# A change to a kernel

A Trainium2 kernel in raw Bass. Each change is traced through the code before it is run; then its result is given, and at the end why.

## The inputs

From the reference program:

~~~python
D_MODEL = 1024
BATCH = 1
SEQ = 512
DEPTH = 2
CHUNK = 64
EPS = 1e-6
PLE_DIM = 256
D_FF = 2816
FFN_RES = 0.5
N_EVEN = (DEPTH + 1) // 2
N_ODD = DEPTH // 2
GLA_HEADS = 4
GLA_V = D_MODEL // 2
GLA_DV = GLA_V // GLA_HEADS
GLA_QK = GLA_V // 2
GLA_DK = GLA_QK // GLA_HEADS
GLA_RANK = 16
GLA_GATE_TEMP = 16.0
LRU_WIDTH = D_MODEL // 2
LRU_BLOCKS = 8
LRU_BW = LRU_WIDTH // LRU_BLOCKS
CONV_W = 4
LRU_C = 8.0
MIX0_SPLITS = [int(c) for c in np.cumsum([GLA_QK, GLA_QK, GLA_V, GLA_V, GLA_RANK, LRU_WIDTH])]
MIX0_COLS = 2 * GLA_QK + 2 * GLA_V + GLA_RANK + 2 * LRU_WIDTH
MIX0_OUT = GLA_V + LRU_WIDTH
HG_DK = 128
HG_HEADS = D_MODEL // HG_DK
HG_DV = 128
HG_K = HG_HEADS * HG_DK
HG_V = HG_HEADS * HG_DV
MIX1_SPLITS = [HG_K, 2 * HG_K, 2 * HG_K + HG_V]
MIX1_COLS = 2 * HG_K + 2 * HG_V
MLA_HEADS = 8
QK_NOPE_DIM = 64
QK_ROPE_DIM = 32
V_HEAD_DIM = 64
Q_LORA_RANK = 256
KV_LORA_RANK = 128
QK_HEAD_DIM = QK_NOPE_DIM + QK_ROPE_DIM
D_ATTN = MLA_HEADS * V_HEAD_DIM
def setup_inputs(seed=0):
    out = dict(first_inputs(seed))
    for name, value in second_inputs(seed + 1).items():
        if name != "x":
            out[name + "_2"] = value
    return out
def setup_inputs(seed=0):
    import zlib
    import numpy as np
    out = dict(_drawn_inputs(seed))
    spreads = {}
    factors = {'ple_norm': 4.833,
     'gla_gate_bias': 3.187,
     'gla_head_norm': 2.734,
     'lru_conv_b': 2.976,
     'lru_ba': 8.0,
     'lru_bx': 8.0,
     'hgrn_lb_logits': 8.0,
     'hgrn_head_norm': 2.746,
     'norm2_w_2': 2.731,
     'b_ada_2': 3.376,
     'q_a_norm_w_2': 8.0,
     'kv_a_norm_w_2': 8.0,
     'q_nope_norm_w_2': 8.0,
     'q_pe_norm_w_2': 8.0,
     'k_nope_norm_w_2': 8.0,
     'k_pe_norm_w_2': 8.0,
     'conv_b_2': 8.0,
     'd_skip_2': 3.068,
     'ssd_norm_w_2': 4.032}
    for name, (base, spread) in spreads.items():
        noise = np.random.default_rng([zlib.crc32(name.encode()), seed]).standard_normal(out[name].shape)
        drawn = base * np.exp(spread * noise) if base else spread * noise
        out[name] = __import__('jax').numpy.asarray(drawn.astype(out[name].dtype))
    for name, factor in factors.items():
        out[name] = (out[name] * factor).astype(out[name].dtype)
    return out
~~~

## The kernel

This version passes the check below. Parts that the changes do not touch are left out, as marked.

~~~python
import numpy as np
from contextlib import ExitStack
import concourse.bass as bass
from concourse import mybir
F32 = mybir.dt.float32
F32R = mybir.dt.float32r
I32 = mybir.dt.int32
ALU = mybir.AluOpType
ACT = mybir.ActivationFunctionType
AX = mybir.AxisListType
MUL, ADD, SUB, MAX, MIN = ALU.mult, ALU.add, ALU.subtract, ALU.max, ALU.min
D, S, NF, FT, EPS = 1024, 512, 2816, 22, 1e-6
# ... lines 13 to 34 left out
class Engine:
    def __init__(self, e):
        self.e, self.seen, self.prev, self.side = e, {}, None, []
    def wait_ge(self, sig, key):
        if self.e is None:
            return
        v = sig.value[key]
        if self.seen.get(sig.sem.name, 0) < v:
            self.seen[sig.sem.name] = v
            self.e.wait_ge(sig.sem, v)
# ... lines 45 to 49 left out
    def dma(self, dst, src):
        return self.issue(lambda e: e.dma_start(dst, src))
    def beside(self, chain):
        self.side.append(chain)
        return chain
    def advance(self):
        for c in list(self.side):
            if next(c, 0) == 0 and c in self.side:
                self.side.remove(c)
    def finish(self, chain):
        while chain in self.side:
            self.advance()
class Scalar(Engine):
    def f(self, out, in_, func, **kw):
        return self.issue(lambda e: e.activation(out, in_, func, **kw))
class Vector(Engine):
    def tt(self, out, a, b, op):
        return self.issue(lambda e: e.tensor_tensor(out, a, b, op))
    def ts(self, out, a, s1, op0, s2=None, op1=None):
        if op1 is None:
            return self.issue(lambda e: e.tensor_scalar(out, a, s1, None, op0))
        return self.issue(lambda e: e.tensor_scalar(out, a, s1, s2, op0, op1))
    def stt(self, out, a, s, b, op0, op1):
        return self.issue(lambda e: e.scalar_tensor_tensor(out=out, in0=a, scalar=s, in1=b, op0=op0, op1=op1))
    def copy(self, out, a):
        return self.issue(lambda e: e.tensor_copy(out, a))
    def recip(self, out, a):
        return self.issue(lambda e: e.reciprocal(out, a))
    def scan(self, out, m, a):
        return self.issue(lambda e: e.tensor_tensor_scan(out, m, a, 0.0, MUL, ADD))
    def rmin(self, out, a):
        return self.issue(lambda e: e.tensor_reduce(out, a, AX.X, MIN))
    def rsum(self, out, a):
        return self.issue(lambda e: e.tensor_reduce(out, a, AX.X, ADD))
    def turn_squares(self, out, a):
        return self.issue(lambda e: e.transpose(out, a))
    def set(self, out, v):
        return self.issue(lambda e: e.memset(out, v))
    def select(self, out, pattern, base, mult, op, fill):
        return self.issue(lambda e: e.affine_select(out=out, in_=out, compare_op=op, fill=fill, base=base,
                                                    pattern=pattern, channel_multiplier=mult))
class Tensor(Engine):
    def mm(self, out, l, r, start=True, stop=True):
        return self.issue(lambda e: e.matmul(out, l, r, start=start, stop=stop, skip_group_check=True))
    def tr(self, out, in_, ident):
        return self.issue(lambda e: e.transpose(out, in_, ident))
    def three(self, out, hi, lo, a_h, a_l, start, stop):
        self.mm(out, lo, a_h, start, False)
        self.mm(out, hi, a_l, False, False)
        return self.mm(out, hi, a_h, False, stop)
INS = ['x', 'p', 'ffn_norm', 'ffn_w1', 'ffn_w3', 'ffn_w2', 'mix_norm', 'ple_norm', 'ple_proj', 'ple_gate',
       'final_norm', 'm0_w_in', 'gla_gate_up', 'gla_gate_bias', 'gla_head_norm', 'lru_conv_w', 'lru_conv_b',
       'lru_wa', 'lru_ba', 'lru_wx', 'lru_bx', 'lru_lambda', 'm0_w_out', 'm1_w_in', 'hgrn_lb_logits',
       'hgrn_head_norm', 'm1_w_out', 'c_2', 'positions_2', 'norm1_w_2', 'norm2_w_2', 'w_ada_2', 'b_ada_2',
       'w_in_2', 'q_a_norm_w_2', 'w_q_up_2', 'kv_a_norm_w_2', 'w_kv_up_2', 'q_nope_norm_w_2',
       'q_pe_norm_w_2', 'k_nope_norm_w_2', 'k_pe_norm_w_2', 'conv_w_2', 'conv_b_2', 'dt_bias_2', 'a_log_2',
       'd_skip_2', 'ssd_norm_w_2', 'w_out_2', 'w_gate_up_2', 'w_down_2', 'inv_freq']
STAGES = [("ffn", 0, 0), ("mix0",), ("ffn", 0, 1), ("ple", 0), ("ffn", 1, 0), ("mix1",), ("ffn", 1, 1),
          ("ple", 1), ("final",), ("mix2", 0), ("ffn2", 0), ("mix2", 1), ("ffn2", 1)]
NEXT = dict(zip(STAGES, [*STAGES[1:], None]))
BEFORE = dict(zip(STAGES[1:], STAGES))
SHIFTED = {3: (0, 1, 2), 4: (3, 4, 5), 5: (6, 7)}
ADDED = {2: (0,), 3: (1, 2), 4: (3,), 5: (4, 5), 6: (6,)}
ADDED_LATE = {2: (0,), 3: (1, 2), 4: (3,), 5: (4,), 6: (5,)}
DEFERRED = ("ffn", "mix0", "mix1", "ple")
FIRST = {"ffn": [("w1", 0), ("w1", 1), ("w3", 0)], "ffn2": [("w1", 0), ("w1", 1)], "mix0": [("lr", 0), ("k", 0), ("k", 1)],
# ... lines 116 to 125 stand in the diff
BETWEEN = [("xb", 4), ("xb", 5), ("xb", 6), ("xb", 7), ("z", 2), ("z", 3)]
TURNED = [(0,), (1,), (2,), (3,), (4, 5), (6, 7), (), ()]
def parts_of(s):
    if WOVEN[s]:
        return (range(0, 7), ((0, 8), (8, 6))), (range(7, 11), ((14, 8),))
    return (range(0, 11), ((0, 8), (8, 8), (16, 6))),
def rounds(s):
    left = None
    def rest():
        yield "part", *left, 3
        yield "part", *left, 2
        yield "joined", *left, 0
    for js, ks in parts_of(s):
        for j in js:
            for w in ("w1", "w3"):
                if (w, j) in WOVEN[s]:
                    for p in PARTS:
                        yield "part", w, j, p
                    if left:
                        yield from rest()
                    yield "part", w, j, 7
                    yield "joined", w, j, 1
                    left = w, j
                    continue
                yield "run", w, 2 * j, 0
                if left:
                    yield from rest()
                    left = None
                    yield "run", w, 2 * j + 1, 0
                    yield "post", w, 2 * j, 0
                else:
                    yield "post", w, 2 * j, 0
                    yield "run", w, 2 * j + 1, 0
                yield "post", w, 2 * j + 1, 0
        for m in range(4):
            for k in ks:
                for a in range(2):
                    yield "out", k, 2 * m + a, (k == ks[0]) + 2 * (k == ks[-1]) + 4 * (ks[-1][0] + ks[-1][1] == FT)
                    if left:
                        yield from rest()
                        left = None
def build(nc, I, out):
    with ExitStack() as ctx:
        off = [nc.sbuf_base + (-nc.sbuf_base) % 64]
        def place(name, shape, dt, o):
            return nc.alloc_sbuf_tensor_at(name, shape, dt, offset=o)
        def sb(name, shape, dt=F32, alias=None):
            n = 4 * int(np.prod(shape[1:]))
            o = off[0] if alias is None else alias
            if alias is None:
                off[0] += n + (-n) % 32
            return place(name, shape, dt, o), o
        x, _ = sb("x", [128, 8, S])
        hh, o_h = sb("hh", [128, 8, S], F32R)
        hl, o_l = sb("hl", [128, 8, S], F32R)
        sp, _ = sb("sp", [128, 16, S], F32, o_h)
        ar, o_a = sb("ar", [128, 2 * FT, S])
        uh, _ = sb("uh", [128, FT, S], F32R, o_a)
        ul, _ = sb("ul", [128, FT, S], F32R, o_a + FT * S * 4)
        ch, _ = sb("ch", [128, 8, S], F32R, o_a)
        cl, _ = sb("cl", [128, 8, S], F32R, o_a + 8 * S * 4)
        raw = [sb(f"raw{i}", [128, 2048])[0] for i in range(RAW)]
        wh = [sb(f"wh{i}", [128, 1024], F32R)[0] for i in range(SUBS)]
        wl = [sb(f"wl{i}", [128, 1024], F32R)[0] for i in range(SUBS)]
        VT, _ = sb("VT", [128, 3 * 128])
        identr, _ = sb("ident", [128, 128], F32R)
        ident = identr[:, :].bitcast(F32)
        ones, _ = sb("ones", [128, 128])
        quarter, _ = sb("quarter", [128, 128])
        above, _ = sb("above", [128, 128], F32R)
        turns, _ = sb("turns", [128, 2, 4, 16])
        rowv, _ = sb("rowv", [128, 144])
        R, _ = sb("R", [128, S])
        sq = [sb(f"sq{i}", [128, S])[0] for i in range(2)]
        acc, _ = sb("acc", [128, S])
# ... lines 201 to 203 left out
        adab, _ = sb("ada", [128, 512])
        adaq, _ = sb("adaq", [128, 64])
        mod, _ = sb("mod", [128, 96])
        G, _ = sb("G", [128, 8])
        small, _ = sb("small", [128, 160])
# ... lines 209 to 240 left out
        hi_part, squared, curved = signal("hi_part"), signal("squared"), signal("curved")
# ... lines 242 to 245 left out
        def chunk(key, names, kt, width, pieces, parts):
            n = len(chunks)
            chunks.append((kt, width, pieces))
            for i, (nm, pt) in enumerate(zip(names, parts)):
                c, w, t0, tn = pt if len(pt) == 4 else (*pt, 0, kt)
                G_of[(key, *nm)] = n_mm[0]
                order.append(("mm", n_mm[0], n, c, w, t0, tn))
# ... lines 253 to 265 left out
        def plan_ada(n):
            for _ in range(n):
# ... lines 268 to 270 left out
                chunks.append((8, 256, [(0, I['w_ada_2'][l][:, c * 256:c * 256 + 256])]))
                order.append(("ada", i, n))
                tail[n] = (ada_summed, i)
                ada_at.append(n_mm[0])
                if i % 8 == 7:
                    ada_due[max(n_mm[0] + 1, 5)] = i
        def plan_ffn(key, w1, w3, w2):
            at = {}
            for what, w, i, p in rounds(key):
                j = i if what in ("part", "joined") else i // 2
                if what in ("part", "run", "out"):
                    if (w, j) not in at:
                        at[w, j] = len(chunks)
                        kt, move = 8, (w1 if w == "w1" else w3)[:, 256 * j:256 * j + 256] if what != "out" else None
                        if what == "out":
                            kt, move = w[1], w2[128 * w[0]:128 * (w[0] + w[1]), 256 * j:256 * j + 256]
                        chunks.append((kt, 256, [(0, move)]))
                    n = at[w, j]
                    tail[n] = (lo_split, n_mm[0])
                    if what == "part":
                        G_of[(key, w, j, "part", p)] = n_mm[0]
                        part_of[n_mm[0]] = key, w, j, p
                        order.append(("mm", n_mm[0], n, p, 0, 0, 0))
                    else:
                        G_of[(key, "w2", w[0], i) if what == "out" else (key, w, i)] = n_mm[0]
                        order.append(("mm", n_mm[0], n, 128 * (i % 2), 128, 0, chunks[n][0]))
                    n_mm[0] += 1
                plan_ada(ADA_AFTER[key].get((what, w, i), 0))
        for st in STAGES:
            if st[0] == "ffn":
# ... lines 301 to 335 left out
            elif st[0] == "ffn2":
# ... lines 337 to 341 left out
        def raw_view(n):
            kt, width, _ = chunks[n]
            return raw[n % RAW][:, 0:kt * width].rearrange("p (t n) -> p t n", t=kt)
        room, before, halves, filled = {}, {}, [0], {}
# ... lines 346 to 357 left out
        for g, (s, w, j, p) in part_of.items():
# ... lines 359 to 362 left out
        for o in order:
            if o[0] == "ada":
                lo_order.append((max(due[last], 2), last, 1, o))
            else:
                last = o[1]
                lo_order.append((due[last], last, 0, o))
        for g, (s, w, j, p) in part_of.items():
            at_part = {c: due[G_of[(s, w, j, "part", c)]] for c in (1, 3, 4, 5)}
            if p == 1:
                lo_order.append((due[g], g, 1, ("mix", 7, part_of[g], shape[g][0])))
            elif p == 4:
                lo_order.append((due[g] + 1, -3, 0, ("mix", 6, part_of[g], shape[g][0])))
                lo_order.append((due[g] + 1, -1, 0, ("mix", 5, part_of[g], shape[g][0])))
            elif p == 3:
                late = at_part[3] - 2 <= at_part[5]
                lo_order.append((max(at_part[3] - 2, at_part[5]), g if late else -2, 1, ("mix", 3, part_of[g], shape[g][0])))
# ... lines 379 to 396 left out
        woven_at = {}
        for st in STAGES:
            for i, (w, j) in enumerate(sorted(WOVEN.get(st, ()), key=lambda c: (c[1], c[0]))):
                woven_at[st, w, j] = i
        def first_of(s):
            return min(g for k, g in G_of.items() if k[0] == s)
        def h_end(s):
            names = {"ffn": ("w3", 21), "ffn2": ("w3", 21), "mix0": ("xg", 3), "mix1": ("g", 7), "ple": ("gate", 7), "mix2": ("z", 3)}
# ... lines 405 to 410 left out
        for l in range(2):
            shift_of[G_of[(("ffn2", l), "w1", 0)]] = (("ffn2", l), 0)
            for q in range(4):
                shift_of[G_of[(("mix2", l), "T", q)]] = (("mix2", l), 4 * (q // 2))
        def end_of(s):
            return max(g for k, g in G_of.items() if k[0] == s)
        vec_at, vec_moves, vec_rows = {}, [], [0, 128, 256]
        def vec(name, tile, src=None, n=None, pieces=None):
# ... lines 419 to 421 left out
            for dst, s in pieces or [((0, n, 0, 128), src)]:
                vec_moves.append((tile, V[p + dst[0]:p + dst[1], tile, dst[2]:dst[3]], s))
# ... lines 424 to 459 left out
        def u_high(s, t):
            return uh[:, t - 14 if WOVEN[s] and t > 13 else t, :]
        def u_low(s, t):
            return ul[:, t if not WOVEN[s] or t > 13 else low_slot[t], :]
# ... lines 464 to 477 left out
        def apart():
            for _ in range(4):
                yield 1
        bank_of = {}
        class Banks:
            def __init__(self, pe):
                self.pe, self.turn, self.held, self.kept = pe, 0, set(), {}
            def take(self, key, hold=False, freed=None):
                while self.turn % 8 in self.held:
# ... lines 487 to 504 left out
        def left_of(key):
            return (left(key), key)
        def pe_program(e):
# ... lines 508 to 516 left out
            def weights(g, k=4):
# ... lines 518 to 520 left out
                hi, lo, _ = split_views(g)
# ... lines 522 to 525 left out
            def freed(s, name):
                if name[0] == "out":
                    return (x_new, (s, name[1]))
                if s[0] in ("ffn", "ffn2") and name[0] == "w3":
                    return (worked, (s, "gv", name[1]))
            def begin(s, names, ah, al, key, ks=range(8)):
                for _ in slices_of(s, names, ah, al, key, ks):
                    pass
            def slices_of(s, names, ah, al, key, ks):
                bs = []
                for k in ks:
                    a_h, a_l = tile(ah, k), tile(al, k)
                    for i, n in enumerate(names):
                        g = G_of[(s, *n)]
                        if i == len(bs):
                            step(g)
                            begun.add(g)
                            bs.append(banks.take((s, *n), True, freed(s, n)))
# ... lines 544 to 647 left out
            def opened(s, names):
                gs = [G_of[(s, *n)] for n in names]
                bs = []
                for g, n in zip(gs, names):
                    step(g)
                    begun.add(g)
                    bs.append(banks.take((s, *n), True, freed(s, n)))
# ... lines 655 to 673 left out
            def enter(s):
# ... lines 675 to 677 left out
                if s[0] in DEFERRED:
# ... lines 679 to 687 left out
                    if s == STAGES[0]:
# ... lines 689 to 691 left out
                        product(s, ("w3", 1), hh, hl, (s, "h"), True)
                        begun.add(G_of[(s, "w3", 1)])
# ... lines 694 to 710 left out
            def output():
                for t in range(8):
                    while t not in shown:
# ... lines 714 to 723 left out
            def woven_part(s, w, j, p):
# ... lines 725 to 728 left out
                elif p == 4:
                    banks.take((s, "Y", w, j), True)
                b = ps((s, "X" if p in (1, 6, 7) else "Y", w, j))
# ... lines 732 to 753 left out
                elif p == 2:
                    banks.drop((s, "Y", w, j))
            def out_run(s, nxt, k0, kt, t, p):
# ... lines 757 to 771 left out
                if p & 6 == 6 and nxt is None:
                    shown.append(t)
            def emptied_by(s, p, t):
                return (worked, (s, "turned", p & 4, t)) if s[0] == "ffn" else (x_new, (s, t)) if p & 4 else (worked, (s, "first", t))
            def ffn(s, nxt):
                chain = None
                for what, w, i, p in rounds(s):
                    if what == "run":
                        product(s, (w, i), hh, hl, (s, "h"))
                    elif what == "part":
                        woven_part(s, w, i, p)
                    elif what == "out":
# ... lines 784 to 831 left out
            def mix0(s, nxt):
# ... lines 833 to 841 left out
                def decay():
# ... lines 843 to 847 left out
                    for _ in range(6):
# ... lines 849 to 932 left out
            def mix1(s, nxt):
# ... lines 934 to 936 left out
                def decay(g):
                    for _ in range(11):
                        yield 1
                dec = []
                for t in range(8):
                    product(s, ("z", t), hh, hl, h)
                    if t % 4 == 3:
                        dec.append(pe.beside(decay(t // 4)))
# ... lines 945 to 1018 left out
            def mix2(s, nxt):
# ... lines 1020 to 1278 left out
                for _ in slices:
                    pass
                out_product(s, nxt, False, mixed_h, mixed_l)
            def constants():
# ... lines 1283 to 1288 left out
                for _ in range(6):
# ... lines 1290 to 1301 left out
            for _ in range(4):
# ... lines 1303 to 1314 left out
            for _ in range(14):
# ... lines 1316 to 1319 left out
            for i, s in enumerate(STAGES):
                if i == 1:
                    pe.finish(con)
                {"ffn": ffn, "ffn2": ffn, "mix0": mix0, "mix1": mix1, "mix2": mix2, "ple": ple, "final": final}[s[0]](s, NEXT[s])
        def act_program(e):
# ... lines 1325 to 1327 left out
            def step(g):
                while at[0] < len(hi_order) and due[hi_order[at[0]]] <= g:
                    i = hi_order[at[0]]
                    at[0] += 1
                    hi, _, src = split_views(i)
# ... lines 1333 to 1365 left out
            def norm_tile(s, t):
                name, i = {"ffn": lambda: ("ffn_norm", 16 * s[1] + 8 * s[2]), "mix0": lambda: ("mix_norm", 0),
# ... lines 1368 to 1395 left out
            def modulated(s, sh, t):
# ... lines 1397 to 1402 left out
                else:
                    act.wait_ge(*((formed, (s, "h0", t)) if t < 7 else (used, G_of[(s, "w1", 1)])))
# ... lines 1405 to 1413 left out
            def enter(s):
# ... lines 1415 to 1417 left out
                if s[0] in DEFERRED:
                    begin(s, names[:2])
                    if s == STAGES[0]:
                        step(1)
                        next(con)
                        product(s, "w3", 1)
                        begun.add(G_of[(s, "w3", 1)])
# ... lines 1425 to 1432 left out
                        for c in range(2):
                            act.wait_ge(formed, (s, "pt", c))
                            act.f(ch[:, c, :], ps((s, "pt", c))[:, :], ACT.Copy).then_inc(hi_part, (s, "p", c))
                    product(s, *names[2])
                    begun.add(G_of[(s, *names[2])])
                    act.wait_ge(formed, ("al", s))
                    act.f(R[:, :], ps(("al", s))[:, :], ACT.Copy).then_inc(left(("al", s)), ("al", s))
                    return
                if s[0] == "mix2":
                    entered(s)
                    return
                begin(s, names)
                for t in range(8):
                    if t == 5:
                        step(G_of[(s, "w1", 1)])
                    modulated(s, 3, t)
                act.f(R[:, :], ps(("al", s))[:, :], ACT.Copy).then_inc(left(("al", s)), ("al", s))
            def output():
                bufs = [T1[0], T1[1], T3[0], T3[1], sq[0], sq[1], acc, R]
                for t in range(8):
                    while t not in shown:
                        yield 1
                    if t < 6:
                        yield 1
                    if t == 7:
                        act.wait_ge(formed, ("res", "half"))
                        key = ("res", "half")
                        act.f(bufs[t][:, 0:256], ps(key)[:, 0:256], ACT.Copy).then_inc(left(key), key)
                    elif t % 2 or t == 6:
                        act.wait_ge(formed, ("res", t))
                        act.f(bufs[t][:, :], ps(("res", t))[:, :], ACT.Copy).then_inc(left(("res", t)), ("res", t))
            shown = []
            def gated(s, w, t):
                a = t % 2
                if w == "w3":
                    act.wait_ge(worked, (s, "gv", t))
                    act.f(u_high(s, t), T3[a][:, :], ACT.Copy).then_inc(hi_part, (s, "u", t))
                elif (w, t // 2) in WOVEN[s]:
                    if s[0] == "ffn":
                        act.wait_ge(worked, (s, "gate", t))
                    else:
                        act.wait_ge(*((worked, (s, "odd", w, t // 2)) if a else left_of((s, "Y", w, t // 2))))
                    act.f(T1[a][:, :], T1[a][:, :], ACT.Silu).then_inc(curved, (s, "g", t))
                elif s[0] == "ffn":
                    act.wait_ge(*left_of((s, "w1", t)))
                    act.f(T1[a][:, :], T1[a][:, :], ACT.Silu).then_inc(curved, (s, "g", t))
                elif t < 2:
                    act.wait_ge(*left_of((s, "w1", t)))
                    act.wait_ge(*left_of((s, "c")))
                    act.f(T1[a][:, :], T1[a][:, :], ACT.Silu, bias=t8[4][:, a:a + 1]).then_inc(curved, (s, "g", t))
                else:
                    act.wait_ge(used, G_of[(s, "w1", t)])
                    act.wait_ge(worked, (s, "gv", t - 2))
                    act.f(T1[a][:, :], ps((s, "w1", t))[:, :], ACT.Silu).then_inc(left((s, "w1", t)), (s, "w1", t))
            def differences(s):
                for _ in range(1 if s[0] == "ffn" else 4):
                    yield 1
                for some in ((0, 2), (1, 3)):
                    for c in some:
                        act.wait_ge(worked, (s, "diff", c))
                        act.f(diff_h[:, c, :, :], diff[:, c, :, :], ACT.Copy).then_inc(hi_part, (s, "diff", c))
                    yield 1
            def woven_part(s, w, j, p):
                g = G_of[(s, w, j, "part", p)]
                step(g)
                act.advance()
                pq = sq[woven_at[s, w, j] % 2]
                b = ps((s, "X", w, j))
                if p == 1:
                    act.wait_ge(used, g)
                    act.f(pq[:, 0:256], b[:, 0:256], ACT.Copy).then_inc(curved, (s, "p1", w, j))
                elif p == 6:
                    act.wait_ge(used, g)
                    act.f(pq[:, 256:S], b[:, 0:256], ACT.Copy).then_inc(curved, (s, "p16", w, j))
                elif p == 7:
                    act.wait_ge(used, g)
                    act.f(acc[:, 0:256], b[:, 0:256], ACT.Copy).then_inc(left((s, "X", w, j)), (s, "X", w, j))
            def ffn(s, nxt):
                if WOVEN[s]:
                    act.beside(differences(s))
                chain, later = None, []
                for what, w, i, p in rounds(s):
                    if what == "run":
                        product(s, w, i)
# ... lines 1517 to 1535 stand in the diff
                                shown.append(i)
                enter(nxt)
                if nxt is None:
                    act.finish(chain)
            def out_product(s, nxt, rest=False):
                if not rest:
                    begin(s, [("out", 0), ("out", 1)])
                for t in range(8):
                    product(s, "out", t)
                    if t == 0:
                        step(G_of[(s, "out", 1)])
                    after(nxt, t)
                enter(nxt)
            def ple(s, nxt):
                added = ADDED_LATE if nxt[0] == "final" else ADDED
                normed = norm_tile if nxt[0] in DEFERRED else gained
                for k in range(8):
                    product(s, "gate", k)
                    if k == 7:
                        for t in range(2):
                            normed(nxt, t)
                    act.wait_ge(*left_of((s, "gate", k)))
                    act.f(A(16 + k), T3[k % 2][:, :], ACT.Sigmoid).then_inc(curved, (s, "g", k))
                    for t in added.get(k, ()):
                        squares(nxt, t)
                normed(nxt, 2)
                if nxt[0] == "final":
                    squares(nxt, 6)
                    normed(nxt, 3)
                    squares(nxt, 7)
                else:
                    squares(nxt, 7)
                    normed(nxt, 3)
                if nxt[0] == "final":
                    step(G_of[(normed_by(nxt), "T", 0)])
                for t in range(4, 8):
                    normed(nxt, t)
                enter(nxt)
            def final(s, nxt):
                entered(nxt)
                act.wait_ge(formed, ("al", s))
                act.f(R[:, :], ps(("al", s))[:, :], ACT.Copy).then_inc(left(("al", s)), ("al", s))
            def part(key, src, dst):
                act.f(dst, src, ACT.Copy).then_inc(hi_part, key)
            def mix0(s, nxt):
                Gc = sm[:, 0:16].rearrange("p (j c) -> p j c", j=2)
                kdt = A(8, 2).rearrange("p a n -> p (a n)").rearrange("p (b n) -> p b n", b=4)
                bufs = [T1[0], T1[1], T3[0], T3[1]]
                for n in (("lr", 0), ("k", 0), ("k", 1)):
                    product(s, *n)
                def decay():
                    w2 = A(0, 2)
                    for j in range(2):
                        act.wait_ge(formed, (s, "gate", j))
                        act.f(A(j), ps((s, "gate", j))[:, :], ACT.Abs, bias=col("gla_gate_bias", j)).then_inc(curved, (s, "abs", j))
                    yield 1
                    act.own()
                    act.f(w2, w2, ACT.Exp, scale=-1.0).then_inc(curved, (s, "exp"))
                    act.own()
                    act.f(w2, w2, ACT.Ln, bias=1.0).then_inc(curved, (s, "ln"))
                    yield 1
                    yield 1
                    for j in range(2):
                        act.wait_ge(worked, (s, "scan", 1))
                        act.f(Gc[:, j, :], A(16 + j).rearrange("p (c n) -> p c n", n=64)[:, :, 63], ACT.Exp,
                              scale=1 / 16).then_inc(curved, (s, "gc", j))
# ... lines 1602 to 1700 left out
            def mix1(s, nxt):
# ... lines 1702 to 1739 left out
                for t in range(8):
                    product(s, "z", t)
                    if t % 4 == 3:
                        dec.append(act.beside(decay(t // 4)))
# ... lines 1744 to 2047 left out
            def split(g, half):
                hi, _, src, key = slices(g, half)
# ... lines 2050 to 2073 left out
            for i, s in enumerate(STAGES):
                if i == 1:
                    act.finish(con)
                {"ffn": ffn, "ffn2": ffn, "mix0": mix0, "mix1": mix1, "mix2": mix2, "ple": ple, "final": final}[s[0]](s, NEXT[s])
        def dve_program(e):
# ... lines 2079 to 2082 left out
            def shifted(g, some=None):
                s, first = shift_of[g]
                n, _, _, t0, tn = shape[g]
                w, rows, o = (256, some, 24) if s[0] == "ffn2" else (424, range(t0, t0 + tn), 0)
                src = raw_view(n)
                dve.wait_ge(raw_in[n % RAW], n)
                for t in rows:
                    k = first + t
                    shift = mod[:, 48 * s[1] + o + k:48 * s[1] + o + k + 1]
                    if k == 0:
                        dve.wait_ge(*left_of(("ada", 47 if s[1] else 23)))
                        if s[0] == "ffn2":
                            dve.wait_ge(formed, (("mix2", s[1]), "row"))
                        elif s[1]:
                            dve.wait_ge(formed, (("ffn2", 0), "c"))
# ... lines 2098 to 2102 left out
            def chunk_turned():
                i = unturned.pop()
# ... lines 2105 to 2110 left out
            def step(g):
                waiting = list(unturned)
# ... lines 2113 to 2115 left out
            def mixed_weights(dst, chunk, n):
                s, w, j, _ = chunk
# ... lines 2118 to 2128 left out
            def split_ahead(g):
# ... lines 2130 to 2138 left out
                while at[0] < len(lo_order) and lo_order[at[0]][0] <= g:
# ... lines 2140 to 2147 left out
                    else:
                        _, i, n = o
# ... lines 2150 to 2165 left out
                        unturned.append(i)
# ... lines 2167 to 2196 left out
            def norm_tile(s, t):
                name, i = {"ffn": lambda: ("ffn_norm", 16 * s[1] + 8 * s[2]), "mix0": lambda: ("mix_norm", 0),
# ... lines 2199 to 2263 left out
            def enter(s):
# ... lines 2265 to 2267 left out
                if s[0] in DEFERRED:
# ... lines 2269 to 2286 left out
                    if s == STAGES[0]:
                        product(s, "w3", 1)
                        begun.add(G_of[(s, "w3", 1)])
# ... lines 2290 to 2298 left out
                step(G_of[(s, "w1", 1)])
                dve.wait_ge(formed, (s, "c"))
                dve.rsum(t8[4][:, 0:2], ps((s, "c"))[:, 0:256].rearrange("p (a n) -> p a n", a=2)).then_inc(left((s, "c")), (s, "c"))
            def output():
                bufs = [T1[0], T1[1], T3[0], T3[1], sq[0], sq[1], acc, R]
                for t in range(8):
                    while t not in shown:
# ... lines 2306 to 2316 left out
            def silu_done(s, t):
                plain = s[0] == "ffn2" and t > 1 and ("w1", t // 2) not in WOVEN[s]
                dve.wait_ge(*(left_of((s, "w1", t)) if plain else (curved, (s, "g", t))))
# ... lines 2320 to 2322 left out
            def run_done(s, w, t):
                a = t % 2
                if w == "w1":
                    if s[0] == "ffn" or t < 2:
                        dve.wait_ge(used, G_of[(s, "w1", t)])
                        dve.wait_ge(*left_of(("al", s)))
                        dve.tt(T1[a][:, :], ps((s, "w1", t))[:, :], R[:, :], MUL).then_inc(left((s, "w1", t)), (s, "w1", t))
                    return
                dve.wait_ge(used, G_of[(s, "w3", t)])
# ... lines 2332 to 2334 left out
                dve.tt(T3[a][:, :], ps((s, "w3", t))[:, :], T1[a][:, :], MUL).then_inc(worked, (s, "gv", t))
                low_gated(s, t)
            def joined(s, w, j, a):
                t = 2 * j + a
                to = (T1 if w == "w1" else T3)[a][:, :]
                y = ps((s, "Y", w, j))
                dve.wait_ge(*((worked, (s, "gv", t - 2)) if w == "w1" else (lo_part, (s, "u", t - 2))))
# ... lines 2342 to 2345 left out
                else:
                    dve.wait_ge(used, G_of[(s, w, j, "part", 2)])
                    dve.wait_ge(curved, (s, "p16", w, j))
                    dve.tt(to, y[:, :], sq[woven_at[s, w, j] % 2][:, :], ADD).then_inc(left((s, "Y", w, j)), (s, "Y", w, j))
            def gated(s, w, t):
                to = (T1 if w == "w1" else T3)[t % 2][:, :]
                done = (worked, (s, "odd", w, t // 2)) if t % 2 else left_of((s, "Y", w, t // 2))
                dve.wait_ge(*done)
                if w == "w1":
                    dve.tt(to, to, R[:, :], MUL).then_inc(worked, (s, "gate", t))
                else:
                    silu_done(s, t)
                    dve.tt(to, to, T1[t % 2][:, :], MUL).then_inc(worked, (s, "gv", t))
            def differences(s):
                if s[0] == "ffn2":
# ... lines 2361 to 2378 left out
                yield 1
                for some in ((0, 2), (1, 3)):
                    for c in some:
                        dve.wait_ge(worked, (s, "diff", 3))
                        dve.wait_ge(hi_part, (s, "diff", c))
                        dve.tt(diff_l[:, c, :, :], diff[:, c, :, :], diff_h[:, c, :, :].bitcast(F32), SUB).then_inc(lo_part, (s, "diff", c))
                    yield 1
            def added(s, nxt, t, p):
                dve.wait_ge(used, end_run(s, t, p))
                b = ps((s, "o", p & 4, t))
                key = (x_new, (s, t)) if p & 4 else (worked, (s, "first", t))
                if s[0] == "ffn":
                    dve.tt(T1[t % 2][:, :], b[:, :], R[:, :], MUL).then_inc(worked, (s, "turned", p & 4, t))
                    x_free(s, t)
                    dve.own()
                    dve.stt(x[:, t, :], T1[t % 2][:, :], 0.5, x[:, t, :], MUL, ADD).then_inc(*key)
                    return
                x_free(s, t)
                f = mod[:, 48 * s[1] + 40 + t:48 * s[1] + 41 + t]
                if not p & 4 or nxt or t < 7:
                    dve.stt(x[:, t, :], b[:, :], f, x[:, t, :], MUL, ADD).then_inc(*key)
                    return
                dve.stt(x[:, t, 0:256], b[:, 0:256], f, x[:, t, 0:256], MUL, ADD).then_inc(x_new, (s, "half"))
                dve.stt(x[:, t, 256:S], b[:, 256:S], f, x[:, t, 256:S], MUL, ADD).then_inc(*key)
            def end_run(s, t, p):
                return G_of[(s, "w2", parts_of(s)[-1 if p & 4 else 0][1][-1][0], t)]
            def out_run(s, nxt, k0, kt, t, p):
                step(G_of[(s, "w2", k0, t)])
                dve.advance()
                if p & 4 and nxt and nxt[0] == "mix2":
                    for q in {(2, 0, 1): (0,), (3, 0, 0): (1, 2), (3, 0, 1): (3,)}.get((t // 2, 0 if k0 in (14, 16) else k0, t % 2), ()):
                        shifted(G_of[(nxt, "T", q)])
            def ffn(s, nxt):
                if WOVEN[s]:
                    token = dve.beside(differences(s))
                    if s[0] == "ffn":
                        next(token)
                        next(token)
                chain, later = None, []
                def settle():
                    for c in list(later):
                        c[0] -= 1
                        if c[0] == 0:
                            later.remove(c)
                            if c[1] == "low":
                                low_gated(s, c[2])
                            else:
                                gated(s, *c[1:])
                                if c[1] == "w3":
                                    later.append([2, "low", c[2]])
                for what, w, i, p in rounds(s):
                    if what == "run":
                        product(s, w, i)
                    elif what == "part":
                        step(G_of[(s, w, i, "part", p)])
                        dve.advance()
                    if what in ("part", "post"):
                        settle()
                    if what == "post":
                        run_done(s, w, i)
                    elif what == "joined":
                        joined(s, w, i, p)
                        if w == "w3" or s[0] == "ffn":
                            later.append([1, w, 2 * i + p])
                    elif what == "out":
                        if p & 5 == 5 and i == 0:
                            if nxt is None:
# ... lines 2446 to 2455 stand in the diff
                            after(nxt, i)
                            if nxt is None:
                                shown.append(i)
                enter(nxt)
                if nxt is None:
                    dve.finish(chain)
            def out_product(s, nxt, gate=None, rest=False):
                if nxt[0] == "ffn2":
                    gains(nxt, "norm2", 4).then_inc(worked, (nxt, "G"))
                if not rest:
                    begin(s, [("out", 0), ("out", 1)])
                for t in range(8):
                    product(s, "out", t)
                    dve.wait_ge(used, G_of[(s, "out", t)])
                    x_free(s, t)
                    b = ps((s, "out", t))
                    if gate:
                        dve.stt(x[:, t, :], b[:, :], gate(t), x[:, t, :], MUL, ADD).then_inc(x_new, (s, t))
                    else:
                        dve.tt(x[:, t, :], b[:, :], x[:, t, :], ADD).then_inc(x_new, (s, t))
                    if t == 0:
                        step(G_of[(s, "out", 1)])
                    after(nxt, t)
                    if nxt[0] == "ffn2" and t in SHIFTED:
                        shifted(G_of[(nxt, "w1", 0)], SHIFTED[t])
                enter(nxt)
            def ple(s, nxt):
                added = ADDED_LATE if nxt[0] == "final" else ADDED
                def add(t):
                    dve.wait_ge(formed, (s, "pj", t))
                    dve.wait_ge(curved, (s, "g", t))
                    dve.tt(A(16 + t), ps((s, "pj", t))[:, :], A(16 + t), MUL).then_inc(left((s, "pj", t)), (s, "pj", t))
                    dve.own()
                    x_free(s, t)
                    dve.tt(x[:, t, :], x[:, t, :], A(16 + t), ADD).then_inc(x_new, (s, t))
                if nxt[0] == "final":
                    to = normed_by(nxt)
                    gains(to, "norm1", 1).then_inc(worked, (to, "G0"))
                    dve.own()
                    dve.tt(G[:, :], G[:, :], cols("final_norm", 0, 8), MUL).then_inc(worked, (to, "G"))
                    dve.stt(f2, cols("final_norm", 0, 8), 1.0, cols("final_norm", 0, 8), MUL, MUL).then_inc(worked, (nxt, "f2", 0))
                    dve.own()
                    dve.ts(f2, f2, EPS, ADD).then_inc(worked, (nxt, "f2", 1))
                    dve.own()
                    dve.ts(f2[:, 7:8], f2[:, 7:8], 1 / D, MUL).then_inc(worked, (nxt, "f2"))
                normed = norm_tile if nxt[0] in DEFERRED else gained
                for k in range(8):
                    product(s, "gate", k)
                    if nxt[0] == "final" and 2 < k < 6:
                        shifted(G_of[(to, "T", k - 3)])
                    if k == 7:
                        normed(nxt, 0)
                    dve.wait_ge(used, G_of[(s, "gate", k)])
                    dve.wait_ge(*left_of(("al", s)))
                    if k > 1:
                        dve.wait_ge(curved, (s, "g", k - 2))
                    dve.tt(T3[k % 2][:, :], ps((s, "gate", k))[:, :], R[:, :], MUL).then_inc(left((s, "gate", k)), (s, "gate", k))
                    for t in added.get(k, ()):
                        add(t)
                    for t in added.get(k, ()):
                        add_square(nxt, t)
                normed(nxt, 1)
                if nxt[0] == "final":
                    add(6)
                add(7)
                if nxt[0] == "final":
                    add_square(nxt, 6)
# ... lines 2523 to 2730 left out
            def mix1(s, nxt):
# ... lines 2732 to 2735 left out
                def decay(g):
                    ts = range(4 * g, 4 * g + 4)
                    z4, w4 = A(16 + 4 * g, 4), A(8 + 4 * g, 4)
                    for _ in range(4):
# ... lines 2740 to 2768 left out
                for t in range(8):
                    product(s, "z", t)
                    scaled_out(s, ("z", t), A(16 + t))
                    if t % 4 == 3:
                        dec.append(dve.beside(decay(t // 4)))
# ... lines 2774 to 2852 left out
            def mix2(s, nxt):
# ... lines 2854 to 3182 left out
                while next(ssd, 0):
# ... lines 3184 to 3288 left out
            for i, s in enumerate(STAGES):
                if i == 1:
                    dve.finish(con)
                {"ffn": ffn, "ffn2": ffn, "mix0": mix0, "mix1": mix1, "mix2": mix2, "ple": ple, "final": final}[s[0]](s, NEXT[s])
        def pool_program(e):
# ... lines 3294 to 3314 left out
            def roots(s):
                if s is not None:
                    pool.wait_ge(*((worked, ("tk", s)) if s[0] in ("mix2", "ffn2") else left_of(("tm", s))))
                    power(rtok, tk, 4, ("rtok", s))
            def inputs(s):
# ... lines 3320 to 3322 left out
                pool.wait_ge(used, G_of[(BEFORE[s], "w2", *((14, 0) if WOVEN[BEFORE[s]] else (0, 7)))])
# ... lines 3324 to 3403 left out
            def ffn(s, nxt):
# ... lines 3405 to 3418 left out
            for s in STAGES:
                {"ffn": ffn, "ffn2": ffn, "mix0": mix0, "mix1": mix1, "mix2": mix2, "ple": ple, "final": final}[s[0]](s, NEXT[s])
        def sp_program(e):
            sp_q = Engine(e)
            def send(n):
# ... lines 3424 to 3426 left out
                for c, src in pieces:
                    if len(src.shape) == 2:
                        moves.append((v[:, :, c:c + src.shape[1]], src.rearrange("(t p) n -> p t n", p=128)))
                    else:
                        w, n_h = src.shape[1] * src.shape[2], src.shape[2]
                        for t in range(kt):
                            moves.append((v[:, t, c:c + w].rearrange("p (h n) -> p h n", n=n_h), src[128 * t:128 * t + 128]))
# ... lines 3434 to 3483 left out
~~~

## The check

Each version is built for the chip and then run in the instruction-level simulator with its race detector on. The run must end, and the outputs must be finite and agree with the reference within bounds. A version can fail by a data race, a semaphore race, a deadlock, NaN or inf, wrong values, a read of memory that it has not written, or a refusal by the build. The simulator fills memory that was never written with NaN and refuses most reads of bytes that still belong to an earlier tile.

## Change 1, to the kernel above

~~~diff
--- before.py
+++ after.py
@@ -116,10 +116,11 @@
          "mix1": [("z", 0), ("z", 1), ("z", 2)], "ple": [("gate", 0), ("gate", 1), ("gate", 2)],
          "mix2": [("T", 0)]}
 FFNS = (("ffn", 0, 0), ("ffn", 0, 1), ("ffn", 1, 0), ("ffn", 1, 1), ("ffn2", 0), ("ffn2", 1))
-WOVEN = {s: {("w3", 2), *((w, j) for j in range(3, 11) for w in ("w1", "w3"))} - {("w3", 10)} for s in FFNS}
+WOVEN = {s: {("w3", 2), *((w, j) for j in range(3, 11) for w in ("w1", "w3"))} - {("w3", 10), *([("w3", 6)] if s != ("ffn2", 1) else [])} for s in FFNS}
 PARTS = (1, 4, 6, 5)
-ADA_AFTER = {s: {("out", k, t): 1 + (s[0] == "ffn" and (k, t) in (((0, 8), 3), ((8, 6), 5))) for k in ((0, 8), (8, 6)) for t in (1, 3, 5, 7)}
-             for s in FFNS[:5]}
+ADA_AFTER = {s: {("post", "w3", 13): 1, ("post", "w3", 21): 1,
+                 **{("out", k, t): 1 + (s[0] == "ffn2" and (k, t) in (((8, 6), 1), ((0, 8), 5), ((0, 8), 7)))
+                    for k in ((0, 8), (8, 6)) for t in (1, 3, 5, 7) if (k, t) != ((0, 8), 1)}} for s in FFNS[:5]}
 ADA_AFTER[FFNS[5]] = {}
 SHARE = {1: (0, 0), 5: (0, 0), 3: (0, 0), 2: (1, 0), 4: (1, 1), 6: (1, 1), 7: (0, 1)}
 MOVING = {5: 0, 6: 1, 7: 2, 4: 3}
@@ -1517,19 +1518,22 @@
                     elif what == "part":
                         woven_part(s, w, i, p)
                     if what in ("part", "post"):
-                        while later:
-                            gated(s, *later.pop(0))
+                        for c in list(later):
+                            c[0] -= 1
+                            if c[0] == 0 or what == "post":
+                                later.remove(c)
+                                gated(s, *c[1:])
                     if what == "post":
                         gated(s, w, i)
                     elif what == "joined":
-                        later.append((w, 2 * i + p))
+                        later.append([2, w, 2 * i + p])
                     elif what == "out":
                         if nxt is None and p & 5 == 5 and i == 0:
                             chain = act.beside(output())
                         step(G_of[(s, "w2", w[0], i)])
                         act.advance()
                         while later:
-                            gated(s, *later.pop(0))
+                            gated(s, *later.pop(0)[1:])
                         if p & 6 == 6:
                             after(nxt, i)
                             if nxt is None:
@@ -2446,10 +2450,9 @@
                                 chain = dve.beside(output())
                             elif nxt[0] == "mix2":
                                 gains(nxt, "norm1", 1).then_inc(worked, (nxt, "G"))
+                        while later:
+                            settle()
                         out_run(s, nxt, *w, i, p)
-                        settle()
-                        while later and p & 2:
-                            settle()
                         if p & 2:
                             added(s, nxt, i, p)
                         if p & 6 == 6:
~~~

### Trace

1. Hunks in diff order.
 - `WOVEN` loses `("w3", 6)` in every FFN stage except `("ffn2", 1)`. It touches `woven_at` (parity of `sq`), the order from `rounds`, and banks X/Y.
 - `ADA_AFTER` is re-keyed: two "post" entries plus "out" entries. It touches the raw chunk order and `ada_due`.
 - ACT `later` in `ffn` becomes a countdown of 2 steps, forced at "post" and at "out". It touches T1, T3, `u_high`, and the order relative to writes of `sq` and `acc`.
 - DVE at "out" drains `later` completely before `out_run`, instead of after it, once or, where `p & 2`, completely.

2. The ada count. Must the number of chunks be 48?
 - Before: 8 outs per stage plus 2 extra in "ffn" gives 10·4 + 8 = 48.
 - After: 2 posts + 7 outs = 9 per "ffn", so 36. `("ffn2", 0)` has 9 + 3 = 12. The total is 48.
 - `("post","w3",13)` is produced only if `("w3", 6)` is unwoven, which holds for `FFNS[:5]`. `("post","w3",21)` exists because `("w3", 10)` was already unwoven. Every key is met.

3. When do the batches fall due? Stage 1 has i = 0..8, with 7 at `(8,6),7`. Batches 15, 23 and 31 fall at `(0,8),7`, `(8,6),5` and `(0,8),5`. In `("ffn2", 0)`, 39 falls at `(0,8),3` and 47 at post 21.
 - `ada_due[max(n_mm[0] + 1, 5)]` for 47 is run `(14,8),1`. The first consumer is `shifted` for `("mix2", 1)` at tile i=5, waiting `left_of(("ada", 47))`. The due run comes four tiles earlier.
 - `("mix2", 0)` needs 23, which the third FFN stage supplies.
 - The old 39 and 47 fell due at part w1 7 4, as the new 7 does. The bodies that serve `ada_due` are left out.

4. The order around j=6 without weaving: parts of w1 6 (1,4,6,5), w3 5 parts 3 and 2, `joined w3 5 0` (t=10), part 7, `joined w1 6 1` (t=13), run w3 12, parts 3 and 2 of w1 6, `joined w1 6 0` (t=12), run 13, post 12, post 13.
 - DVE: part 7 gives gv 10. Part 3 gives gate 13 (in "ffn"). Part 2 gives `low_gated(10)`. Post 12 gives gate 12 and then gv 12.
 - ACT: [2,w3,10] goes to 1 at part 7, and u 10 is issued at part 3. [2,w1,13] issues at part 2. [2,w1,12] is forced at post 12, before `gated(s, "w3", 12)`.
 - DVE's `silu_done` for 12 meets an ACT instruction that itself waits only for gate 12, already issued. No cycle appears. `left` is None at the first out, which `rounds` accepts.

5. Does `woven_at` stay alternating? The indices are w3 2:0, w1 3:1, …, w1 6:7, and now w1 7:8. Two neighbours still use different `sq` buffers.

6. Steady woven order, ACT against DVE for T1/T3: e7 `joined w3 j-1 0`, e8 part w1 j 7, e9 `joined w1 j 1`, e10..e13 w3 j parts 1,4,6,5, e14/e15 w1 j parts 3,2, e16 `joined w1 j 0`, e17 part w3 j 7, e18 `joined w3 j 1`, e19 the next w1 part 1.
 - ACT now issues u(2j-2) at e10, silu 2j+1 at e11, silu 2j at e19, and u(2j+1) one part after e19.
 - DVE needs silu 2j+1 at e19 and silu 2j at the next e8. Both are issued earlier in ACT's stream.
 - `low_gated(2j-2)` comes at e11 in DVE, after u at e10. `joined` for "w3" waits `(lo_part, (s, "u", t - 2))`, so T3 is not overwritten before both readers finish. T1 is guarded by `(worked, (s, "gv", t - 2))`.

7. `acc` has a single buffer. ACT writes it at e17; DVE reads it for the odd half at e9 (body left out). ACT's `gated` at e11 waits on DVE's odd or gate result, which precedes e17. For e18 the wait comes with u(2j+1), before the next part 7. That use closes.

8. `sq`: DVE's `joined w3 j-1 0` at e7 reads `sq[woven_at[s, w, j] % 2][:, :]`. ACT's part 1 of w3 j, two indices later, writes `pq[:, 0:256]` of the same buffer at e10. Formerly `gated` ran at e8 and waited for gv 2j-2, ordering the read first. Now `woven_part` at e10 precedes the `gated` that waits. The same happens at e16/e19. Is the write left unordered?
 - Other orderings at e10: `step(g)` runs before the copy, and `wait_ge(used, g)` needs PE.
 - DVE's `lo_order` puts `("mix", 6, …)` at `due[p4]+1`, which is the due of part 6 if dues advance by one part. ACT's high split of part 6 has that same due and would have to take the mixed weights that DVE forms in that step.
 - With a lookahead of 2 parts that step is e10; with 3 it is e8. Both come after e7 in DVE's in-order queue. With a lookahead of 1, PE's e10 needs the low split made at DVE's e8, also after e7.
 - A lookahead of 4 or more would break the chain. `ar` takes 90112 B, and x, hh and hl take 49152 B. One raw buffer takes 8192 B, and one wh/wl pair another 8192 B. With the remaining buffers, about six such units fit within 208 KiB, which points to a short ring. `SUBS` and the waits in the split are left out, so this is probable rather than shown.

9. DVE's drain at "out". It differs only where `later` is non-empty: `("ffn2", 1)`, with left = w3 6. At `(0,8),0` DVE runs gv 13, then `low_gated(13)`, which waits for ACT's u 13, before its own `step`.
 - ACT at that out runs `step`, `advance`, silu 12, then u 13. Silu 12 needs only `left` of Y from e16; u 13 needs gv 13, already issued.
 - ACT's `step` may need weight slots freed by PE runs before this one, whose low splits DVE has already done. No cycle follows.
 - At `(0,8),1` tile 12 is treated alike, before `(8,6),0` reads it.

10. Weighing. Counts, keys and T1/T3 waits close, and no engine cycle shows. The riskiest new access is ACT's part-1 write of `sq` before its postponed wait. The line that closes it is the mixing entry at `due[g] + 1` in `lo_order`, through ACT's `step(g)` before the copy. If that chain fails, a data race comes first. The forecast is a pass, with that reservation.

Verdict before the run: it passes the check (chance of passing: 64 in 100).

### Result

The version failed with a data race.

~~~text
RaceCondition: Single-core race (core 0)
WRITE(sq0_75) without proper synchronization with prior op READ(sq0_75) which is DVE instruction #108, but this WRITE is only synchronized with DVE instructions through #104.
Prior Instruction I-25907 : DVE TensorTensor wait:S[weights_used]>=21 out=[dt.float32@T30_81_set:[[512, 128], [1, 512]]] in=[dt.float32@ps0_set:[[512, 128], [1, 512]], dt.float32@sq0_75_set:[[512, 128], [1, 512]]] op=AluOpType.add  update:S[emptied0]++1
[cut]
~~~

## Trying a fix

Step 8 names the fault. The read is `joined` for `("w3", 2)`: `weights_used` 21 counts through its part 2, and it writes T30 from ps0 and sq0. The write, whose own line is cut, is likely ACT's part 1 of `("w3", 3)`, ordered only through DVE #104, before #108.

~~~diff
--- before.py
+++ after.py
@@ -1501,4 +1501,7 @@
                 b = ps((s, "X", w, j))
                 if p == 1:
+                    for c in WOVEN[s]:
+                        if woven_at[(s, *c)] == woven_at[s, w, j] - 2:
+                            act.wait_ge(*left_of((s, "Y", *c)))
                     act.wait_ge(used, g)
                     act.f(pq[:, 0:256], b[:, 0:256], ACT.Copy).then_inc(curved, (s, "p1", w, j))
~~~

Each part 1 now waits for the even-half `joined` two woven indices earlier, the last DVE read of that `sq` buffer; part 6 follows on ACT. That `joined` needs only ACT work issued earlier, so no cycle appears, and later increments of that bank follow its reuse. `acc` stays ordered by the `gated` waits. The remaining risk is a second race in left-out code, such as the weight slots or the moved ada chunks, hidden by this one. Chance of passing: 80 in 100.

The patched version deadlocked.

~~~text
DeadlockException: Deadlock detected!
simulate(): machine quiescent with 52 timeline(s) still parked — deadlock:
  core 0 I-16974: parked on DeviceAcquire { device: Engine { engine: PE, component: WAIT_STAGE }, role: OTHER, parts: DeviceParts { mask: 65535, mode: 0 } }
  core 0 I-16974: parked on SemWait { wait: SyncWait { sync_type: semaphore, id: 117, ant_name: Some("lo_split"), wait_mode: sem_ge_imm, wait_value: Some(824), wait_reg: None }, receive_overhead_ns: 29 }
  core 0 I-16975: parked on DeviceAcquire { device: Engine { engine: PE, component: WAIT_STAGE }, role: OTHER, parts: DeviceParts { mask: 65535, mode: 0 } }
  core 0 I-16976: parked on DeviceAcquire { device: Engine { engine: PE, component: WAIT_STAGE }, role: OTHER, parts: DeviceParts { mask: 65535, mode: 0 } }
[cut]
~~~

### A second try, on top of the first

The race of the first try is gone, and a deadlock that it hid shows. The PE waits for `lo_split` 824; DVE's lines are cut. In `("ffn2", 0)` the change puts chunk 47 at `("post", "w3", 21)`, so its batch falls due at run `(14, 8)`, 1. DVE, at `(14, 8)`, 0 and before `out_run` with its `step`, runs `gains(nxt, "norm1", 1)` for `("mix2", 1)`. Its body is left out; likely it waits for `("ada", 47)`, like the printed `shifted`, so DVE stops before the low splits that the PE awaits. Step 3 took `shifted` as first consumer. One repair is to finish the 48 chunks before that point. Moving one chunk to `(0, 8)`, 1 puts 47 at `(8, 6)`, 7, due at w1 7 part 4 as before the change; dropping it would break the count.

~~~diff
--- before.py
+++ after.py
@@ -119,7 +119,7 @@
 WOVEN = {s: {("w3", 2), *((w, j) for j in range(3, 11) for w in ("w1", "w3"))} - {("w3", 10), *([("w3", 6)] if s != ("ffn2", 1) else [])} for s in FFNS}
 PARTS = (1, 4, 6, 5)
-ADA_AFTER = {s: {("post", "w3", 13): 1, ("post", "w3", 21): 1,
+ADA_AFTER = {s: {("post", "w3", 13): 1, ("post", "w3", 21): int(s[0] == "ffn"),
                  **{("out", k, t): 1 + (s[0] == "ffn2" and (k, t) in (((8, 6), 1), ((0, 8), 5), ((0, 8), 7)))
-                    for k in ((0, 8), (8, 6)) for t in (1, 3, 5, 7) if (k, t) != ((0, 8), 1)}} for s in FFNS[:5]}
+                    for k in ((0, 8), (8, 6)) for t in (1, 3, 5, 7) if s[0] == "ffn2" or (k, t) != ((0, 8), 1)}} for s in FFNS[:5]}
 ADA_AFTER[FFNS[5]] = {}
 SHARE = {1: (0, 0), 5: (0, 0), 3: (0, 0), 2: (1, 0), 4: (1, 1), 6: (1, 1), 7: (0, 1)}
~~~

The four "ffn" stages keep 9 chunks each and `("ffn2", 0)` keeps 12: one at post 13 and eleven at outs, so the total stays 48. Batch 47 is due at w1 7 part 4, before `gains`; batch 39 moves to run `(0, 8)`, 3, with chunk 40 two runs behind chunk 39, the spacing batch 15 already has. The risk is that `gains` does not wait for chunk 47, or that left-out ring code blocks elsewhere. Chance of passing: 72 in 100.

The patched version passed the check.

The run confirms that both reported faults are gone, not why: the wait inside `gains` is a guess at a left-out line. A chip was not tried. The `left_of` wait cures the race; its `woven_at` difference of 2 also covers the w1 buffers. It does not act at each part 1, as the first try wrote: the first two woven chunks of a stage, with indices 0 and 1, match no earlier chunk and get no added wait. What is given up is some of ACT's freedom at part 1 and, in `("ffn2", 0)`, the new place of one ada chunk. The move was not tested without the wait.

## Why change 1 failed

A write must be ordered after an earlier read of the same bytes, here by a wait on the reader's completion or on a result that comes after it. Before the change, ACT's `gated` at the intervening part 7 waited for a DVE result issued after the read; the countdown moved that wait behind the next part's copy. A chip is exposed too: the Trainium skill's architecture overview calls unsynchronized concurrent access to the same memory a real hazard. Corruption on a chip was not run.

The second fault has another rule: an in-order engine must not wait for a result whose production needs work that stands later in its own queue. Before the change, chunk 47 came in the first block of outs, so its batch was due long before DVE's `gains` for `("mix2", 1)`. That `gains` waits for it is likely, not shown.

The trace in hindsight. Step 8 named the right pair and the lost wait, "Now `woven_part` at e10 precedes the `gated` that waits". It then closed the gap through the mixing entry and a lookahead guessed from an SBUF byte total, though it had noted that a lookahead of four or more breaks that chain. The first run shows that no such chain covered the read.

The printed code offered a firmer test. In ACT's part 1 the direct wait is `act.wait_ge(used, g)`, a PE signal, and nothing there waits on the `left` of Y that the read increments. A prefetched weight split covers the read only if its place in DVE's queue is shown to come after it. Step 10 ranked this access riskiest and still took the guess as its closing line.

Step 3 was also too quick. It called `shifted` at i=5 the first consumer of the last ada batch, but `gains(nxt, "norm1", 1)` runs on DVE at `(14, 8)`, 0, one run before that batch falls due. The deadlock after the first try, and its absence once the batch was moved, fit a wait there; the body of `gains` is left out. Step 10's "no engine cycle shows" is no proof either: the order of `gains` and the batch's due run was printed and was not compared, and the second run deadlocked.

Step 8's other case, the even `joined` of one w1 chunk against part 1 of the next, has the same shape. No message reports it, and the wait in the patched version covers it as well.

To carry over. When a deferred step carries a cross-engine wait that also guarded reuse of a buffer, find for each next write of that buffer a wait, earlier in the writer's queue, on the reader's completion or on a result that can only come after it; do not let a prefetch distance inferred from buffer space stand in for it. When work is moved later, check every consumer of its result, the first one above all.
